# A change to a kernel

A Trainium2 kernel in raw Bass. Each change is traced through the code before it is run; then its result is given, and at the end why.

## The inputs

From the reference program:

~~~python
D_MODEL = 1024
BATCH = 1
SEQ = 256
DEPTH = 2
CHUNK = 64
Q_BLOCK = 128
PLE_DIM = 256
MLA_HEADS = 4
MLA_NOPE = 64
MLA_ROPE = 32
MLA_V = 64
MLA_Q_RANK = 192
MLA_KV_RANK = 128
ROPE_THETA = 10000.0
DIFF_HEADS = 4
DIFF_QK = 64
DIFF_V = 2 * DIFF_QK
SB_HEADS = 4
SB_D = 64
REL_BUCKETS = 32
REL_MAX_DIST = 128
N_EXPERTS = 16
N_GROUPS = 4
EXPERTS_PER_GROUP = N_EXPERTS // N_GROUPS
TOP_K = 2
D_EXPERT = 512
MLA_IN = MLA_Q_RANK + MLA_KV_RANK + MLA_ROPE
DIFF_IN = 2 * DIFF_HEADS * 2 * DIFF_QK + DIFF_HEADS * DIFF_V
SB_IN = 3 * SB_HEADS * SB_D
D_IN = MLA_IN + DIFF_IN + SB_IN
D_MIX = MLA_HEADS * MLA_V + DIFF_HEADS * DIFF_V + SB_HEADS * SB_D
DEEPNORM_ALPHA = (2 * DEPTH) ** 0.25
DEEPNORM_BETA = (8 * DEPTH) ** -0.25
EPS = 1e-5
NEG_INF = -1e30
N_META = 16
GRID_W = 64
BLOCK = 128
FRONT_PAD = BLOCK - N_META
EPS_2 = 1e-6
D_FF = 4 * D_MODEL
A_HEADS = 4
A_DK = 128
A_DV = 128
A_CHUNK = 64
A_CONV = 5
A_QKW = A_HEADS * A_DK
A_VW = A_HEADS * A_DV
B_HEADS = 8
B_KV = 2
def setup_inputs(seed=0):
    out = dict(first_inputs(seed))
    for name, value in second_inputs(seed + 1).items():
        if name != "x":
            out[name + "_2"] = value
    return out
def setup_inputs(seed=0):
    import zlib
    import numpy as np
    out = dict(_drawn_inputs(seed))
    spreads = {}
    factors = {'mla_q_norm': 8.0,
     'mla_kv_norm': 4.355,
     'attn_norm_g_2': 3.746,
     'a_out_norm_g_2': 6.909,
     'b_q_norm_g_2': 8.0,
     'b_k_norm_g_2': 8.0,
     'b_sink_2': 8.0,
     'c_q_norm_g_2': 8.0,
     'c_k_norm_g_2': 8.0}
    for name, (base, spread) in spreads.items():
        noise = np.random.default_rng([zlib.crc32(name.encode()), seed]).standard_normal(out[name].shape)
        drawn = base * np.exp(spread * noise) if base else spread * noise
        out[name] = __import__('jax').numpy.asarray(drawn.astype(out[name].dtype))
    for name, factor in factors.items():
        out[name] = (out[name] * factor).astype(out[name].dtype)
    return out
~~~

## The kernel

This version passes the check below. Parts that the changes do not touch are left out, as marked.

~~~python
import concourse.bass as bass
from concourse import mybir
from contextlib import ExitStack
import numpy as np
import math
F32 = mybir.dt.float32
I32 = mybir.dt.int32
ALU = mybir.AluOpType
ACT = mybir.ActivationFunctionType
AX = mybir.AxisListType
P = 128
DM = 1024
KC = DM // P
S = 256
NT = S // P
DEPTH = 2
CHUNK = 64
PLE = 256
NEG = -1e30
EPS = 1e-5
ALPHA = float((2 * DEPTH) ** 0.25)
MLA_H, MLA_NOPE, MLA_ROPE, MLA_V, MLA_QR, MLA_KVR = 4, 64, 32, 64, 192, 128
MLA_QK = MLA_NOPE + MLA_ROPE
HALF = MLA_ROPE // 2
MLA_IN = MLA_QR + MLA_KVR + MLA_ROPE
DIFF_H, DIFF_QK, DIFF_V = 4, 64, 128
DIFF_W = DIFF_H * 2 * DIFF_QK
SB_H, SB_D = 4, 64
SB_W = SB_H * SB_D
COL_DQ = MLA_IN
COL_DK = COL_DQ + DIFF_W
COL_DV = COL_DK + DIFF_W
COL_SQ = COL_DV + DIFF_H * DIFF_V
COL_SV = COL_SQ + 2 * SB_W
NE, NG, EPG, DE = 16, 4, 4, 512
FC = DE // P
CAP = 64
ROUNDS = S // CAP
JOBS = NE + 1
TWO_PI_PARTS = (6.28125, 0.0019350051879882812, 3.019916050561733e-07)
PI_IN = 3.1415925
T5_EDGES = [(14, -90), (13, -63), (12, -45), (11, -31), (10, -22), (9, -15), (8, -11)] \
    + [(b, -b) for b in range(7, -1, -1)] \
    + [(16 + n, n) for n in range(1, 9)] + [(25, 12), (26, 16), (27, 23), (28, 32), (29, 46), (30, 64), (31, 91)]
NEDGE = len(T5_EDGES)
N_META, GRID_W, LEVELS = 16, 64, 7
NT2 = NT + 1
LT = S + N_META
EPS2 = 1e-6
D_FF = 4 * DM
A_H, A_D, A_CONV = 4, 128, 5
A_W = A_H * A_D
NA = 3 * A_H
B_H, B_KV, B_HD, B_WIN = 8, 2, 64, 128
B_QW, B_KVW = B_H * B_HD, B_KV * B_HD
C_H, C_KV, C_HD = 8, 2, 128
C_QW, C_KVW = C_H * C_HD, C_KV * C_HD
GRP = 4
CONV_IN = LT + A_CONV - 1
BA = 4 * A_H
KVB = BA + 2 * B_KVW
TOKP = NT2 * P
def rows(t):
    return P if t < NT else N_META
def cols(t):
    return slice(t * P, t * P + rows(t))
def const_tables():
    parts, at, n = [], {}, 0
    def add(name, a):
        nonlocal n
        a = np.asarray(a, np.float32)
        if a.ndim == 1:
            a = np.tile(a[None], (P, 1))
        at[name] = (n, a.shape[1])
        parts.append(a)
        n += a.shape[1]
# ... lines 77 to 87 left out
    add("iota_desc", np.tile(NE - np.arange(NE), NT))
# ... lines 89 to 92 left out
        half, blk = r >> lev & 1, r >> (lev + 1)
# ... lines 94 to 115 left out
EDGE_BUCKETS = [b for b, _ in sorted(T5_EDGES, key=lambda x: x[1])]
NSLOT = 6
SLOT_W = 4096
def program(nc, A, out):
    ctx = ExitStack()
    with ctx:
        def sb(name, n, dt=F32):
            return ctx.enter_context(nc.sbuf_tensor(name, [P, n], dt))
        def sem(name):
            return ctx.enter_context(nc.semaphore(name))
        ps = ctx.enter_context(nc.psum_tensor("ps", [P, 8, 512], F32))
        ring = sb("ring", NSLOT * SLOT_W)
        consts = sb("consts", CONST1)
        h_t = sb("h", 3 * DM)
        hT_t = sb("hT", KC * 272)
        y_t = sb("y", NT * DM)
        ln_par = sb("ln_par", 2 * DM)
        bias_t = sb("bias", DIFF_H * 384)
        arena = sb("arena", 14000)
        small = sb("small", 754)
        prm = sb("prm", MLA_QR + MLA_KVR + DIFF_V + 4 * DIFF_QK)
        ones = sb("ones", P)
        small2 = sb("small2", 671)
        def C(name):
            a, n = CAT[name]
            if a < CONST1:
                return consts[:, a:a + n]
            return ln_par[:, a - CONST1:a - CONST1 + n] if a < CONST2 else bias_t[:, a - CONST2:a - CONST2 + n]
        ident = C("ident")
        h = h_t[:, :].rearrange("p (t d) -> p t d", d=DM)
        hT = hT_t[:, 0:KC * S].rearrange("p (k s) -> p k s", s=S)
        y = y_t[:, :].rearrange("p (t d) -> p t d", d=DM)
        ln_g, ln_b = ln_par[:, 0:DM], ln_par[:, DM:2 * DM]
        bias = bias_t[:, :].rearrange("p (h w) -> p h w", h=DIFF_H)
        def slot(n, k):
            w = SLOT_W // k
            return ring[:, n * SLOT_W:(n + 1) * SLOT_W].rearrange("p (k w) -> p k w", w=w)
        def view(a, n, **kw):
            v = arena[:, a:a + n]
            if kw:
                pat = kw.pop("pat")
                v = v.rearrange(pat, **kw)
            return v
# ... lines 159 to 177 left out
        pick = [view(2048 + i * NT * CAP, NT * CAP, pat="p (t s) -> p t s", t=NT) for i in range(2)]
        pick_gate = [view(2304 + i * NT * CAP, NT * CAP, pat="p (t s) -> p t s", t=NT) for i in range(2)]
        pick_gateT = [view(2560 + i * NT * P, NT * P, pat="p (t s) -> p t s", t=NT)[0:CAP] for i in range(2)]
        xT = [view(3072 + i * KC * CAP, KC * CAP, pat="p (k s) -> p k s", k=KC) for i in range(2)]
        sil = view(4096, DE)[0:CAP]
        hid = view(4608, DE)[0:CAP]
        zero_f = view(5376, 256)
        zeros = zero_f.bitcast(mybir.dt.bfloat16)
        hidT = view(5120, FC * CAP, pat="p (f s) -> p f s", f=FC)
        got = view(9472, DM)[0:CAP]
        ple_sig = view(6144, NT * DM, pat="p (t d) -> p t d", d=DM)
        p_tok = view(8192, NT * PLE, pat="p (t d) -> p t d", d=PLE)
# ... lines 190 to 194 left out
        def tiny(n):
            a = free[0]
            free[0] += n
            return small[:, a:a + n]
# ... lines 199 to 205 left out
        mx, nm, sm, rs = tiny(16), tiny(16), tiny(16), tiny(16)
# ... lines 207 to 242 left out
        WORK2 = 2 * SLOT_W
        def work(a, n, **kw):
            v = ring[:, WORK2 + a:WORK2 + a + n]
            if kw:
                v = v.rearrange(kw.pop("pat"), **kw)
            return v
        def heads(v):
            return v.rearrange("p (h d) -> p h d", h=4)
        U_ = [[heads(work((2 * t + d) * 512, 512)) for d in range(2)] for t in range(NT2)]
        QKT = [[heads(work(3072 + (2 * t + d) * 512, 512)) for d in range(2)] for t in range(NT2)]
        AT = [heads(work(6144 + d * 2048, 512)) for d in range(2)]
        T_ = [heads(work(6656 + d * 2048, 512)) for d in range(2)]
        X_ = [heads(work(7168 + d * 2048, 512)) for d in range(2)]
        BT = [heads(work(7680 + d * 2048, 512)) for d in range(2)]
# ... lines 257 to 278 left out
        def tiny2(n):
            a = free2[0]
            free2[0] += n
            return small2[:, a:a + n]
# ... lines 283 to 295 left out
        ROW = 8 + 8 + A_D + 2 * B_HD + 8 + 2 * C_HD
        o_ = [0]
        def row_par(n):
            a = o_[0]
            o_[0] += n
            return prm[:, a:a + n]
# ... lines 302 to 330 left out
        slot_full = [sem(f"slot_full{i}") for i in range(NSLOT)]
# ... lines 332 to 358 left out
        picked_ready, rank_mm, crowd_ready = sem("picked_ready"), sem("rank_mm"), sem("crowd_ready")
        sel_ready, xg_mm, xg_ev, tr_mm, tr_ev = (sem(n) for n in ("sel_ready", "xg_mm", "xg_ev", "tr_mm", "tr_ev"))
        gu_mm, sil_ev, hid_ev, ht_mm, ht_ev = (sem(n) for n in ("gu_mm", "sil_ev", "hid_ev", "ht_mm", "ht_ev"))
        dn_mm, got_ev, sum_done = sem("dn_mm"), sem("got_ev"), sem("sum_done")
        out_done = sem("out_done")
        MOE_TURNS = NE // 2
        FF_TURNS = D_FF // 512 // 2
        AB_GROUPS = [(s, j, None, P) for s in range(3) for j in range(4)] \
            + [(s, None, t, n) for s, n in ((3, A_W), (4, B_QW), (5, KVB)) for t in range(NT2)]
        NAB = len(AB_GROUPS)
        AB_LAST = [max(i for i, g in enumerate(AB_GROUPS) if g[0] == s) + 1 for s in range(6)]
        C_GROUPS = [(4, t, 0) for t in range(NT)] + [(5, t, 512) for t in range(NT)] + [(0, t, C_QW) for t in range(NT2)]
        NCG = len(C_GROUPS)
        UNITS = [(t, d) for t in (2, 0, 1) for d in range(2)]
        LEVEL_STEPS = [(t, lev, d) for t in (2, 0, 1) for lev in range(1, 4 if t == 2 else LEVELS) for d in range(2)]
        SCAN = [(s, d, ((2, 0, 1), (1, 0, 2))[d][s]) for s in range(3) for d in range(2)]
        def last_level(t, lev):
            return lev == (3 if t == 2 else LEVELS - 1)
        ATT = [[(t, g) for t in range(NT2) for g in range(B_KV)], [(t, g) for t in range(NT) for g in range(C_KV)]]
        ATT_BASE = [0, len(ATT[0])]
# ... lines 379 to 385 left out
        FF_BASE = [ff_full, ff_full2]
        FF_TILES = [NT2, NT]
        FF_N = [LT, S]
        block = ctx.enter_context(nc.Block())
        U_GROUPS = [(0, None, t, MLA_IN) for t in range(NT)] \
# ... lines 391 to 393 left out
        NU = len(U_GROUPS)
        U_LAST = [max(i for i, g in enumerate(U_GROUPS) if g[0] == s) + 1 for s in range(6)]
        W_COLS = [(0, MLA_IN), (COL_DQ, DIFF_W), (COL_DK, DIFF_W), (COL_DV, 512), (COL_SQ, 2 * SB_W), (COL_SV, SB_W)]
        def rounds(eng, l, one_round, spare):
            eng.wait_ge(crowd_ready, l + 1)
            crowded = eng.value_load(crowd[0:1, 0:1].bitcast(I32), min_val=0, max_val=1)
            one_round(l * ROUNDS, 0)
            with eng.If(crowded == 1):
                with eng.Fori(1, ROUNDS) as r:
                    one_round(r + l * ROUNDS, r)
            with eng.Else():
                eng.drain()
                for s, n in spare:
                    eng.sem_inc(s, n * (ROUNDS - 1))
        @block.sync
        def _(sp):
            sp.dma_start(consts[:, :], A["consts"][:, 0:CONST1]).then_inc(const_load, 16)
            def wait_last_experts(l, n):
                last = l * ROUNDS * NE + NE - 2 + n // 3
                if n % 3 < 2:
                    sp.wait_ge(gu_mm, last + 1)
                else:
                    sp.wait_ge(dn_mm, 2 * last + 2)
            for l in range(DEPTH):
                for i, (c0, n) in enumerate(W_COLS):
# ... lines 419 to 422 left out
                    if i == 0:
                        o = KC * MLA_IN
                        sp.dma_start(ring[:, o:o + 384], A["mla_w_uq"][l, 0:P, :]).then_inc(slot_full[i], 16)
                        sp.dma_start(ring[0:MLA_QR - P, o + 384:o + 768], A["mla_w_uq"][l, P:MLA_QR, :]).then_inc(slot_full[i], 16)
                        sp.dma_start(ring[:, o + 768:o + 1280], A["mla_w_ukv"][l]).then_inc(slot_full[i], 16)
                for half in range(2):
                    if half == 0:
                        sp.wait_ge(mq_mm, 4 * (l + 1))
                    sp.wait_ge(u_mm, NU * l + U_LAST[half])
                    sp.dma_start(slot(half, KC), A["w_o"][l].rearrange("(k p) n -> p k n", p=P)[:, :, half * 512:half * 512 + 512]).then_inc(slot_full[half], 16)
                for half in range(2):
                    sp.wait_ge(u_mm, NU * l + U_LAST[2 + half])
                    sp.dma_start(slot(2 + half, KC), A["ple_gate"][l].rearrange("(k p) n -> p k n", p=P)[:, :, half * 512:half * 512 + 512]).then_inc(slot_full[2 + half], 16)
                sp.wait_ge(u_mm, NU * l + U_LAST[4])
                sp.dma_start(ring[:, 4 * SLOT_W:4 * SLOT_W + 2 * DM].rearrange("p (k n) -> p k n", n=DM),
# ... lines 438 to 440 left out
                for d in range(2):
                    for j, (name, k) in enumerate((("w_gate", KC), ("w_up", KC), ("w_down", FC))):
                        n = 3 * d + j
                        sp.wait_ge(*first_free[n])
                        sp.dma_start(slot(n, k), A[name][l, d].rearrange("(k p) n -> p k n", p=P)).then_inc(slot_full[n], 16)
                def expert_loads(R, r, first):
                    with sp.Fori(first, MOE_TURNS) as i:
                        for d in range(2):
                            for j, (name, k) in enumerate((("w_gate", KC), ("w_up", KC), ("w_down", FC))):
                                n = 3 * d + j
                                if j < 2:
                                    sp.wait_ge(gu_mm, i * 2 + R * NE + (d - 1))
                                else:
                                    sp.wait_ge(dn_mm, i * 4 + R * (2 * NE) + (2 * d - 2))
                                src = A[name][l].rearrange("e (k p) n -> e p k n", p=P)[bass.ds(i * 2 + d, 1)].rearrange("e p k n -> (e p) k n")
                                sp.dma_start(slot(n, k), src).then_inc(slot_full[n], 16)
                expert_loads(l * ROUNDS, 0, 1)
                sp.wait_ge(crowd_ready, l + 1)
                crowded = sp.value_load(crowd[0:1, 0:1].bitcast(I32), min_val=0, max_val=1)
                with sp.If(crowded == 1):
                    with sp.Fori(1, ROUNDS) as r:
                        expert_loads(r + l * ROUNDS, r, 0)
                    sp.wait_ge(dn_mm, 2 * NE * ROUNDS * (l + 1))
                with sp.Else():
                    for n in range(NSLOT):
                        sp.wait_ge(slot_full[n], fullm(l, n) + 16 * (MOE_TURNS - 1))
                        sp.sem_inc(slot_full[n], 16 * MOE_TURNS * (ROUNDS - 1))
            def cols_of(name, c0, n):
                return A[name].rearrange("(k p) n -> p k n", p=P)[:, :, c0:c0 + n]
            ab_cols = [0, A_W, 2 * A_W, 3 * A_W, 4 * A_W + BA]
            for i, c0 in enumerate(ab_cols):
                wait_last_experts(DEPTH - 1, i)
                sp.dma_start(slot(i, KC), cols_of("w_in_ab", c0, 512)).then_inc(slot_full[i], 16)
            wait_last_experts(DEPTH - 1, 5)
            w5 = ring[:, 5 * SLOT_W:5 * SLOT_W + KC * KVB].rearrange("p (k n) -> p k n", n=KVB)
            sp.dma_start(w5[:, :, 0:BA], cols_of("w_in_ab", 4 * A_W, BA)).then_inc(slot_full[5], 16)
            sp.dma_start(w5[:, :, BA:KVB], cols_of("w_in_ab", 4 * A_W + BA + B_QW, 2 * B_KVW)).then_inc(slot_full[5], 16)
            for half in range(2):
                sp.wait_ge(ab_mm, AB_LAST[half])
                sp.dma_start(slot(half, KC), cols_of("w_out_ab", half * 512, 512)).then_inc(slot_full[half], 16)
            def ff_load(L, j, n, d):
                if n % 2 == 0:
                    src = A["w_ff1"][L].rearrange("(k p) n -> p k n", p=P)[:, :, bass.ds(j * 512, 512)]
                    sp.dma_start(slot(2 * d, KC), src).then_inc(slot_full[2 * d], 16)
                else:
                    src = A["w_ff2"][L].rearrange("(j k p) n -> j p k n", p=P, k=4)[bass.ds(j, 1)].rearrange("j p k n -> (j p) k n")
                    sp.dma_start(slot(2 * d + 1, 4), src).then_inc(slot_full[2 * d + 1], 16)
            for L in range(DEPTH):
                if L == 0:
# ... lines 490 to 492 left out
                    for half in range(2):
                        sp.dma_start(slot(4 + half, KC), cols_of("w_qkv_c", half * 512, 512)).then_inc(slot_full[4 + half], 16)
                    sp.wait_ge(wo_mm, 3)
                    ff_load(L, 0, 0, 0)
                    sp.wait_ge(wo_mm, 6)
                    ff_load(L, 0, 1, 0)
                else:
# ... lines 500 to 503 left out
                    for half in range(2):
                        sp.wait_ge(c_mm, NT * (half + 1))
                        sp.dma_start(slot(4 + half, KC), cols_of("w_out_c", half * 512, 512)).then_inc(slot_full[4 + half], 16)
                    sp.wait_ge(c_mm, NCG)
                    ff_load(L, 0, 0, 0)
# ... lines 509 to 522 left out
        def _(pool):
            pool.memset(eps2, EPS2)
            pool.memset(ones[:, :], 1.0).then_inc(setup_done, 1)
        @block.tensor
        def _(pe):
            def mm(o, lhsT, rhs, a, z):
                return pe.matmul(o, lhsT, rhs, start=a, stop=z)
            def to_feature_major(src, n):
                for g in range(4):
                    t, c0 = g // 2, 4 * (g % 2)
                    for j in range(4):
                        ins = pe.transpose(ps[:, g, j * P:(j + 1) * P], src[:, t, (c0 + j) * P:(c0 + j + 1) * P], ident)
                    ins.then_inc(hT_mm, 1)
                pe.wait_ge(hT_ev, 4 * (n + 1))
# ... lines 537 to 539 left out
            for l in range(DEPTH):
# ... lines 541 to 564 left out
                for t in range(NT):
                    mm(ps[:, t, 0:384], cqT[:, 0, t * P:(t + 1) * P], ring[:, o:o + 384], True, False)
                    mm(ps[:, t, 0:384], cqT[0:MLA_QR - P, 1, t * P:(t + 1) * P], ring[0:MLA_QR - P, o + 384:o + 768], False, True).then_inc(mq_mm, 1)
                for t in range(NT):
                    mm(ps[:, 2 + t, :], ckT[:, t * P:(t + 1) * P], ring[:, o + 768:o + 1280], True, True).then_inc(mq_mm, 1)
                pe.wait_ge(u_ev, NU * (l + 1))
                pe.wait_ge(mla_q, l + 1)
# ... lines 572 to 581 left out
                def probs_times_v(n, t, src, v, dvw, out_bank):
                    for b in range(t + 1):
                        for hd in range(4):
                            ins = pe.transpose(ps[:, 6 + b, hd * P:(hd + 1) * P], src[:, hd, b * P:(b + 1) * P], ident)
                    ins.then_inc(pT_mm, 1)
                    pe.wait_ge(pT_ev, n + 1)
                    for hd in range(4):
                        for b in range(t + 1):
                            ins = mm(ps[:, out_bank, hd * dvw:(hd + 1) * dvw], pT[:, b, hd, :], v(b, hd), b == 0, b == t)
                    ins.then_inc(o_mm, 1)
# ... lines 592 to 681 left out
                def gather(d, G):
                    pe.wait_ge(sel_ready, G)
                    for c in range(KC):
                        for t in range(NT):
                            ins = mm(ps[:, 4, c * CAP:(c + 1) * CAP], h[:, t, c * P:(c + 1) * P], pick[d][:, t, :], t == 0, t == NT - 1)
                    ins.then_inc(xg_mm, 1)
                def transpose_pick(d):
                    for t in range(NT):
                        ins = pe.transpose(ps[0:CAP, 7, t * P:(t + 1) * P], pick_gate[d][:, t, :], ident)
                    ins.then_inc(tr_mm, 1)
                def expert_round(R, r):
                    gather(0, R * JOBS + 1)
                    transpose_pick(0)
                    with pe.Fori(0, MOE_TURNS) as i:
                        for d in range(2):
                            wg, wu, wd = slot(3 * d, KC), slot(3 * d + 1, KC), slot(3 * d + 2, FC)
                            pe.wait_ge(xg_ev, i * 2 + R * JOBS + (d + 1))
                            pe.wait_ge(tr_ev, i * 2 + R * JOBS + (d + 1))
                            for j, w in enumerate((wg, wu)):
                                pe.wait_ge(slot_full[3 * d + j], i * 16 + r * (16 * MOE_TURNS) + fullm(l, 3 * d + j))
                                for k in range(KC):
                                    ins = mm(ps[0:CAP, 6 + j, :], xT[d][:, k, :], w[:, k, :], k == 0, k == KC - 1)
                            ins.then_inc(gu_mm, 1)
                            gather(1 - d, i * 2 + R * JOBS + (d + 2))
                            pe.wait_ge(hid_ev, i * 2 + R * NE + (d + 1))
                            for f in range(FC):
                                ins = mm(ps[:, 6, f * CAP:(f + 1) * CAP], hid[:, f * P:(f + 1) * P], ident[0:CAP, 0:CAP], True, True)
                            ins.then_inc(ht_mm, 1)
                            transpose_pick(1 - d)
                            pe.wait_ge(slot_full[3 * d + 2], i * 16 + r * (16 * MOE_TURNS) + fullm(l, 3 * d + 2))
                            pe.wait_ge(ht_ev, i * 2 + R * NE + (d + 1))
                            for half in (1, 0):
                                if half == 0:
                                    pe.wait_ge(xg_ev, i * 2 + R * JOBS + (d + 2))
                                for f in range(FC):
                                    ins = mm(ps[0:CAP, 4 + half, :], hidT[:, f, :], wd[:, f, half * 512:half * 512 + 512], f == 0, f == FC - 1)
                                ins.then_inc(dn_mm, 1)
                            for half in (1, 0):
                                pe.wait_ge(got_ev, i * 4 + R * (2 * NE) + (2 * d + 2 - half))
                                for t in range(NT):
                                    mm(ps[:, 2 * t + half, :], pick_gateT[d][:, t, :], got[:, half * 512:half * 512 + 512], False, False)
                    pe.wait_ge(tr_ev, R * JOBS + JOBS)
                rounds(pe, l, expert_round, ((xg_mm, JOBS), (tr_mm, JOBS), (gu_mm, NE), (ht_mm, NE), (dn_mm, 2 * NE)))
                for g in range(4):
                    mm(ps[:, g, :], zeros[:, 0:P], zeros[:, 0:512], False, True).then_inc(sum_done, 1)
            def normed_T(n, hn):
                for t in range(NT2):
                    pe.wait_ge(un_ready, NT2 * n + t + 1)
                    for c in range(KC):
                        b, o = (2 * t + c // 4, (c % 4) * P) if t < NT else (4, c * N_META)
                        ins = pe.transpose(ps[:, b, o:o + rows(t)], un[0:rows(t), t, c * P:(c + 1) * P], ident[0:rows(t), 0:rows(t)])
                        if t == NT and c == KC - 1 or t < NT and c % 4 == 3:
                            ins.then_inc(uT_mm, 1)
                pe.wait_ge(uT_ev, 5 * (n + 1))
# ... lines 736 to 751 left out
                def score(i):
                    t, g = steps[i]
                    if i > 0:
                        pe.wait_ge(s2_ready, base + i)
                    for hd in range(GRP):
                        ins = mm(ps[0:tile_rows(t), hd, 0:LT], q(t, g, hd), k(g), True, True)
                    ins.then_inc(s2_mm, 1)
# ... lines 759 to 946 left out
        def _(act):
            chain = [0]
            def link(ins):
                ins.then_inc(act_chain, 1)
                chain[0] += 1
                act.wait_ge(act_chain, chain[0])
            def copy(o, i, scale=1.0):
                return act.activation(o, i, ACT.Copy, scale=scale)
# ... lines 955 to 958 left out
            def load_prm(l):
                o = 0
                for name, n in (("mla_q_norm", MLA_QR), ("mla_kv_norm", MLA_KVR), ("diff_subln", DIFF_V),
                                ("diff_lambda_q1", 64), ("diff_lambda_k1", 64), ("diff_lambda_q2", 64), ("diff_lambda_k2", 64)):
                    act.dma_start(prm[:, o:o + n], A[name][l].partition_broadcast(P)).then_inc(prm_load, 16)
                    o += n
            def load_ln(n):
                l, which = n // 2, n % 2 + 1
                act.dma_start(ln_g, A[f"ln{which}_g"][l].partition_broadcast(P)).then_inc(ln_load, 16)
                act.dma_start(ln_b, A[f"ln{which}_b"][l].partition_broadcast(P)).then_inc(ln_load, 16)
            def feature_major(n):
                for g in range(4):
                    t, c0 = g // 2, 4 * (g % 2)
                    act.wait_ge(hT_mm, 4 * n + g + 1)
                    copy(hT[:, c0:c0 + 4, t * P:(t + 1) * P], ps[:, g, :].rearrange("p (c s) -> p c s", c=4)).then_inc(hT_ev, 1)
            load_prm(0)
            load_ln(0)
# ... lines 976 to 978 left out
            for l in range(DEPTH):
# ... lines 980 to 1009 left out
                def prob_T(n, t):
                    act.wait_ge(pT_mm, n + 1)
                    for b in range(t + 1):
                        ins = copy(pT[:, b, :, :].rearrange("p h q -> p (h q)"), ps[:, 6 + b, :])
                    ins.then_inc(pT_ev, 1)
# ... lines 1015 to 1041 left out
                for t in range(NT):
                    act.wait_ge(sbo_mm, 2 * l + t + 1)
                    copy(y[:, t, DM - SB_W:DM], ps[:, t, 0:SB_W]).then_inc(sbo_ev, 1)
                feature_major(3 * l + 1)
                act.wait_ge(prm_used, l + 1)
# ... lines 1047 to 1061 left out
                    act.activation(ple_sig[:, t, half * 512:half * 512 + 512], ps[:, g, :], ACT.Sigmoid).then_inc(ple_ev, 1)
                def gathered(d, G):
                    act.wait_ge(xg_mm, G)
                    copy(xT[d].rearrange("p k s -> p (k s)"), ps[:, 4, :]).then_inc(xg_ev, 1)
                def expert_round(R, r):
                    gathered(0, R * JOBS + 1)
                    with act.Fori(0, MOE_TURNS) as i:
                        for d in range(2):
                            act.wait_ge(gu_mm, i * 2 + R * NE + (d + 1))
                            act.activation(sil, ps[0:CAP, 6, :], ACT.Silu).then_inc(sil_ev, 1)
                            gathered(1 - d, i * 2 + R * JOBS + (d + 2))
                            act.wait_ge(ht_mm, i * 2 + R * NE + (d + 1))
                            copy(hidT.rearrange("p f s -> p (f s)"), ps[:, 6, 0:FC * CAP]).then_inc(ht_ev, 1)
                            for half in (1, 0):
                                act.wait_ge(dn_mm, i * 4 + R * (2 * NE) + (2 * d + 2 - half))
                                copy(got[:, half * 512:half * 512 + 512], ps[0:CAP, 4 + half, :]).then_inc(got_ev, 1)
                rounds(act, l, expert_round, ((xg_ev, JOBS), (sil_ev, NE), (ht_ev, NE), (got_ev, 2 * NE)))
                if l + 1 < DEPTH:
                    act.wait_ge(ln_used, 2 * l + 2)
                    load_ln(2 * l + 2)
# ... lines 1082 to 1088 left out
            def squares(n):
                for t in range(NT2):
                    link(act.activation(sq_junk, h[:, t, :], ACT.Square, scale=DM ** -0.5, accum_out=ss2[:, t:t + 1]))
                act.activation(tA[:, 0:1], ss2[:, 0:1], ACT.Copy).then_inc(sq_done, 1)
            def to_yT(n, tiles):
                for t in range(tiles):
                    for half in range(2 if t < NT else 1):
                        i = n + 2 * t + half
                        act.wait_ge(yT_mm, i + 1)
                        if t < NT:
                            ins = copy(uT[:, 4 * half:4 * half + 4, cols(t)], ps[:, 2 * t + half, :].rearrange("p (c s) -> p c s", c=4))
                        else:
                            ins = copy(uT[:, :, cols(t)], ps[:, 4, 0:KC * N_META].rearrange("p (c s) -> p c s", c=KC))
                        ins.then_inc(yT_ev, 1)
            def attend(which, probs, pTs, tile_rows):
                steps, base = ATT[which], ATT_BASE[which]
                def exps(i):
                    t, g = steps[i]
                    r = tile_rows(t)
                    act.wait_ge(s2_ready, base + i + 1)
                    if which == 0:
                        act.activation(sk2[0:r, 4 * i:4 * i + 4], sk2[0:r, 4 * i:4 * i + 4], ACT.Exp)
                    for hd in range(GRP):
                        c = 4 * i + hd
                        ins = act.activation(probs[i % 2][0:r, hd, :], probs[i % 2][0:r, hd, :], ACT.Exp,
                                             bias=nm2[0:r, c:c + 1], accum_out=sm2[0:r, c:c + 1])
                    ins.then_inc(s2_exp, 1)
# ... lines 1116 to 1187 left out
            def feed_forward(L):
                n = FF_N[L]
                act.wait_ge(h_ready, (6, 16)[L])
                squares(2 * L + 1)
                with act.Fori(0, FF_TURNS) as i:
                    for d in range(2):
                        act.wait_ge(f1_ev, i * 8 + (32 * L + 4 * d + 4))
                        for f in range(4):
                            act.wait_ge(f1_mm, i * 8 + (32 * L + 4 * d + f + 1))
                            act.activation(rl[d][:, f, 0:n], ps[:, f, 0:n], ACT.Relu).then_inc(f1_relu, 1)
# ... lines 1198 to 1215 left out
        def _(dve):
            chain = [0]
            def link(ins):
                ins.then_inc(dve_chain, 1)
                chain[0] += 1
                dve.wait_ge(dve_chain, chain[0])
            def tt(o, a, b, op):
                return dve.tensor_tensor(o, a, b, op)
            def ts(o, a, s1, s2, op0, op1=ALU.bypass):
                return dve.tensor_scalar(o, a, s1, s2, op0, op1)
            def stt(o, a, s, b, op0, op1, acc=None):
                return dve.scalar_tensor_tensor(o, a, s, b, op0, op1, accum_out=acc)
            def rsqrt(o, x, n):
                a, xh = rs_a[:, 0:n], rs_xh[:, 0:n]
                link(ts(o.bitcast(I32), x.bitcast(I32), 1, None, ALU.logical_shift_right))
                link(ts(o.bitcast(I32), o.bitcast(I32), -1.0, float(0x5F3759DF), ALU.mult, ALU.add))
                link(ts(xh, x, -0.5, None, ALU.mult))
                for _ in range(4):
                    link(tt(a, o, o, ALU.mult))
                    link(tt(a, a, xh, ALU.mult))
                    link(stt(o, a, 1.5, o, ALU.add, ALU.mult))
# ... lines 1237 to 1269 left out
                        ins = stt(bias[:, hd, :], ge[d], delta_t[:, bass.ds(e * 8 + (4 * d + hd), 1)], bias[:, hd, :], ALU.mult, ALU.add)
                    ins.then_inc(edge_step, 1)
                    dve.wait_ge(edge_step, e * 4 + (3 + 2 * d))
            for l in range(DEPTH):
                lam_init = 0.8 - 0.6 * math.exp(-0.3 * l)
                dve.wait_ge(prm_load, 16 * 7 * (l + 1))
                link(ts(g_sub, g_sub, 1.0 - lam_init, None, ALU.mult))
# ... lines 1277 to 1293 left out
                def rotate(o1, o2, x1, x2, cos, sin, tmp):
                    link(tt(tmp, x2, sin, ALU.mult))
                    link(tt(o1, x1, cos, ALU.mult))
                    link(tt(o1, o1, tmp, ALU.subtract))
                    link(tt(tmp, x1, sin, ALU.mult))
                    link(tt(o2, x2, cos, ALU.mult))
                    return tt(o2, o2, tmp, ALU.add)
# ... lines 1301 to 1340 left out
                for t in range(NT):
# ... lines 1342 to 1344 left out
                    for m in range(2):
# ... lines 1346 to 1349 left out
                        link(dve.tensor_reduce(mx[:, c], prob[m][t], AX.X, ALU.max))
                    ts(nm[:, 8 * t:8 * t + 8], mx[:, 8 * t:8 * t + 8], -1.0, None, ALU.mult).then_inc(s_ready, 1)
                for t in range(NT):
                    r = rs[:, 8 * t:8 * t + 8]
# ... lines 1354 to 1376 left out
                dve.wait_ge(z_sum, l + 1)
                tt(zm, zm, ps[:, 4:8, 0:384], ALU.subtract).then_inc(z_arg, 1)
                def layer_norm(n, add):
                    dve.wait_ge(ln_load, 32 * (n + 1))
# ... lines 1381 to 1395 left out
                def mixed(t, half):
                    dve.wait_ge(mix_mm, 4 * l + 2 * half + t + 1)
                    return ps[:, 4 + 2 * half + t, :]
# ... lines 1399 to 1455 left out
                link(dve.tensor_reduce(crowd[:, 1:2], ps[:, 7, NT * NE:NT * NE + NE], AX.X, ALU.max))
                ts(crowd[:, 0:1].bitcast(I32), crowd[:, 1:2], float(CAP), None, ALU.is_gt).then_inc(crowd_ready, 1)
                def select(d, col, r):
                    a, _ = CAT["iota"]
                    iota = consts[:, bass.ds(r * CAP + a, CAP)]
                    for t in range(NT):
                        own = slot_of[:, bass.ds(col + t * JOBS, 1)]
                        ts(pick[d][:, t, :], iota, own, None, ALU.is_equal)
                        ins = ts(pick_gate[d][:, t, :], iota, own, gate_w[:, bass.ds(col + t * JOBS, 1)], ALU.is_equal, ALU.mult)
                    ins.then_inc(sel_ready, 1)
                def transposed(d, G):
                    dve.wait_ge(tr_mm, G)
                    dve.tensor_copy(pick_gateT[d].rearrange("p t s -> p (t s)"), ps[0:CAP, 7, 0:NT * P]).then_inc(tr_ev, 1)
                def expert_round(R, r):
                    select(0, 0, r)
                    transposed(0, R * JOBS + 1)
                    with dve.Fori(0, MOE_TURNS) as i:
                        for d in range(2):
                            select(1 - d, i * 2 + (d + 1), r)
                            dve.wait_ge(sil_ev, i * 2 + R * NE + (d + 1))
                            tt(hid, sil, ps[0:CAP, 7, :], ALU.mult).then_inc(hid_ev, 1)
                            transposed(1 - d, i * 2 + R * JOBS + (d + 2))
                rounds(dve, l, expert_round, ((sel_ready, JOBS), (hid_ev, NE), (tr_ev, JOBS)))
                for g in range(4):
                    dve.wait_ge(sum_done, 4 * l + g + 1)
                    t, half = g // 2, g % 2
# ... lines 1482 to 1501 left out
            def add_tiles(tiles, wait, bank):
                for half in range(2):
                    for t in range(tiles):
                        wait(half, t)
                        c = slice(half * 512, half * 512 + 512)
                        r = rows(t)
                        tt(h[0:r, t, c], h[0:r, t, c], ps[0:r, bank(half, t), :], ALU.add).then_inc(h_ready, 1)
# ... lines 1509 to 1543 left out
            def rsqrt2(o, x, n):
                a, xh = tA[:, 0:n], tB[:, 0:n]
                link(ts(o.bitcast(I32), x.bitcast(I32), 1, None, ALU.logical_shift_right))
                link(ts(o.bitcast(I32), o.bitcast(I32), -1.0, float(0x5F3759DF), ALU.mult, ALU.add))
                link(ts(xh, x, -0.5, None, ALU.mult))
                for _ in range(4):
                    link(tt(a, o, o, ALU.mult))
                    link(tt(a, a, xh, ALU.mult))
                    link(stt(o, a, 1.5, o, ALU.add, ALU.mult))
            def head_norm(o, x, g_, junk, n, d, r, ss, rst):
                shape = [r, n, d]
                link(tt(junk, x, x, ALU.mult))
                link(dve.tensor_reduce(ss[0:r, :], junk, AX.X, ALU.add))
                link(ts(ss, ss, 1.0 / d, EPS2, ALU.mult, ALU.add))
                rsqrt2(rst, ss, n)
                link(tt(x, x, rst[0:r, :].unsqueeze(2).to_broadcast(shape), ALU.mult))
                link(tt(o, x, g_[0:r, :].unsqueeze(1).to_broadcast(shape), ALU.mult))
# ... lines 1561 to 1624 left out
            link(dve.tensor_copy(gcl, ps[:, 0, 0:48]))
            tt(edec, gcl[:, 24:48], gcl[:, 0:24], ALU.subtract).then_inc(gc_copy, 1)
            step = 0
            shape4 = [P, A_H, P]
            incl = [C("tri_le").unsqueeze(1).to_broadcast(shape4), C("tri_ge").unsqueeze(1).to_broadcast(shape4)]
            eye = ident.unsqueeze(1).to_broadcast(shape4)
            def level_mask(lev, d):
                return C(f"level{lev}_{'fwd' if d == 0 else 'bwd'}").unsqueeze(1).to_broadcast(shape4)
# ... lines 1633 to 1667 left out
            for i, (s, d, t) in enumerate(SCAN):
                c = slice(t * 8 + d * 4, t * 8 + d * 4 + 4)
                def bc(x):
                    return x[:, c].unsqueeze(2).to_broadcast(shape4)
                O = heads(oacc[:, t, :])
# ... lines 1673 to 1719 left out
            def add_tiles_back(L):
                for t in range(FF_TILES[L]):
                    for half in range(2):
                        dve.wait_ge(back_mm, 6 * L + 2 * t + half + 1)
                        c = slice(half * 512, half * 512 + 512)
                        r = rows(t)
                        tt(h[0:r, t, c], h[0:r, t, c], ps[0:r, 2 * t + half, :], ALU.add).then_inc(h_ready, 1)
# ... lines 1727 to 1732 left out
            def axial(o, x, t, n, r):
                xe = x.rearrange("p h (d two) -> p h d two", two=2)
                oe = o.rearrange("p h (d two) -> p h d two", two=2)
                c, s = (a[0:r, t, :].unsqueeze(1).to_broadcast([r, n, 64]) for a in (cos_a, sin_a))
                link(rotate(oe[:, :, :, 0], oe[:, :, :, 1], xe[:, :, :, 0], xe[:, :, :, 1], c, s, crt[0:r, 0:n, :]))
# ... lines 1738 to 1753 left out
def full0(l):
    return slot_count(0, l) + 64
def slot_count(n, l):
    per = 16 * (NE // 2) * ROUNDS + 16 + (48 if n == 0 else 0) + (16 if n < 5 else 0)
    return l * per
def full(l, n):
    return slot_count(n, l) + 16
def fullx(l, n):
    return slot_count(n, l) + (64 if n == 0 else 16) + 16
def fullm(l, n):
    return slot_count(n, l) + (64 if n == 0 else 16) + (16 if n < 5 else 0) + 16
_NAMES = ["x", "p", "positions", "w_in", "mla_q_norm", "mla_w_uq", "mla_kv_norm", "mla_w_ukv", "diff_lambda_q1",
          "diff_lambda_k1", "diff_lambda_q2", "diff_lambda_k2", "diff_subln", "rel_bias", "w_o", "ln1_g", "ln1_b",
          "router_w", "router_b", "w_gate", "w_up", "w_down", "ple_proj", "ple_gate", "ln2_g", "ln2_b"]
def kernel(**inputs):
# ... lines 1769 to 1788 left out
    args = {n[3:]: nc.dram_tensor(n, a.shape, mybir.dt.from_np(a.dtype), kind="ExternalInput").ap() for n, a in arrays.items()}
    o = nc.dram_tensor("out", (S, DM), F32, kind="ExternalOutput").ap()
# ... lines 1791 to 1794 left out
~~~

## The check

Each version is built for the chip and then run in the instruction-level simulator with its race detector on. The run must end, and the outputs must be finite and agree with the reference within bounds. A version can fail by a data race, a semaphore race, a deadlock, NaN or inf, wrong values, a read of memory that it has not written, or a refusal by the build. The simulator fills memory that was never written with NaN and refuses most reads of bytes that still belong to an earlier tile. The race detector takes semaphore waits and drains, with what follows from them, as order. Queue order serves between TensorE's matmuls and transposes, except in the row-tile case below; on another engine it does not order a compute instruction's write after an earlier compute instruction's read, whatever the distance. It also counts as data races, when nothing orders them, two engines on one PSUM bank and 32-partition quadrant, reads included; two matmuls from different row tiles of one tiling mode into one bank and quadrant; and two Pool instructions in which different Q7 cores both read or both write the same 16 partitions, the cores being counted from each operand's start partition. A wait on an engine's compute instruction covers its earlier compute instructions. Most reads of SBUF or PSUM bytes last written under another tensor's name are refused, padding included.

## Change 1, to the kernel above

~~~diff
--- before.py
+++ after.py
@@ -4,6 +4,7 @@
 import numpy as np
 import math
 F32 = mybir.dt.float32
+F32R = mybir.dt.float32r
 I32 = mybir.dt.int32
 ALU = mybir.AluOpType
 ACT = mybir.ActivationFunctionType
@@ -37,6 +38,9 @@
 CAP = 64
 ROUNDS = S // CAP
 JOBS = NE + 1
+UNIT = 1024
+UNITS_E = 12
+HI_BUFS = 4
 TWO_PI_PARTS = (6.28125, 0.0019350051879882812, 3.019916050561733e-07)
 PI_IN = 3.1415925
 T5_EDGES = [(14, -90), (13, -63), (12, -45), (11, -31), (10, -22), (9, -15), (8, -11)] \
@@ -123,15 +127,18 @@
             return ctx.enter_context(nc.sbuf_tensor(name, [P, n], dt))
         def sem(name):
             return ctx.enter_context(nc.semaphore(name))
+        def sb_pair(name, n):
+            at = (nc.sbuf_base + 31) // 32 * 32
+            return sb(name, n), nc.alloc_sbuf_tensor_at(name + "_r", [P, n], F32R, offset=at)
         ps = ctx.enter_context(nc.psum_tensor("ps", [P, 8, 512], F32))
-        ring = sb("ring", NSLOT * SLOT_W)
+        ring, ring_r = sb_pair("ring", NSLOT * SLOT_W)
         consts = sb("consts", CONST1)
         h_t = sb("h", 3 * DM)
-        hT_t = sb("hT", KC * 272)
-        y_t = sb("y", NT * DM)
+        hT_t, hT_r = sb_pair("hT", KC * 272)
+        y_t, y_r = sb_pair("y", NT * DM)
         ln_par = sb("ln_par", 2 * DM)
         bias_t = sb("bias", DIFF_H * 384)
-        arena = sb("arena", 14000)
+        arena, arena_r = sb_pair("arena", 14000)
         small = sb("small", 754)
         prm = sb("prm", MLA_QR + MLA_KVR + DIFF_V + 4 * DIFF_QK)
         ones = sb("ones", P)
@@ -150,8 +157,8 @@
         def slot(n, k):
             w = SLOT_W // k
             return ring[:, n * SLOT_W:(n + 1) * SLOT_W].rearrange("p (k w) -> p k w", w=w)
-        def view(a, n, **kw):
-            v = arena[:, a:a + n]
+        def view(a, n, of=arena, **kw):
+            v = of[:, a:a + n]
             if kw:
                 pat = kw.pop("pat")
                 v = v.rearrange(pat, **kw)
@@ -178,12 +185,24 @@
         pick = [view(2048 + i * NT * CAP, NT * CAP, pat="p (t s) -> p t s", t=NT) for i in range(2)]
         pick_gate = [view(2304 + i * NT * CAP, NT * CAP, pat="p (t s) -> p t s", t=NT) for i in range(2)]
         pick_gateT = [view(2560 + i * NT * P, NT * P, pat="p (t s) -> p t s", t=NT)[0:CAP] for i in range(2)]
-        xT = [view(3072 + i * KC * CAP, KC * CAP, pat="p (k s) -> p k s", k=KC) for i in range(2)]
+        XW = KC * CAP
+        xT_hi, xT_lo = ([view(a + i * XW, XW, of=arena_r, pat="p (k s) -> p k s", k=KC) for i in range(2)] for a in (3072, 11840))
+        xT_hi_f = [view(3072 + i * XW, XW) for i in range(2)]
         sil = view(4096, DE)[0:CAP]
         hid = view(4608, DE)[0:CAP]
         zero_f = view(5376, 256)
         zeros = zero_f.bitcast(mybir.dt.bfloat16)
-        hidT = view(5120, FC * CAP, pat="p (f s) -> p f s", f=FC)
+        hidT_hi, hidT_lo = (view(a, FC * CAP, of=arena_r, pat="p (f s) -> p f s", f=FC) for a in (5120, 5632))
+        hidT_hi_f = view(5120, FC * CAP)
+        w_hi = [(hT_r, y_r)[i // 2][:, (i % 2) * UNIT:(i % 2 + 1) * UNIT].rearrange("p (k n) -> p k n", k=2) for i in range(HI_BUFS)]
+        w_hi_f = [(hT_t, y_t)[i // 2][:, (i % 2) * UNIT:(i % 2 + 1) * UNIT].rearrange("p (k n) -> p k n", k=2) for i in range(HI_BUFS)]
+        def unit(of, d, q):
+            n = 3 * d + q // 4
+            v = of[:, n * SLOT_W:(n + 1) * SLOT_W]
+            if q < 8:
+                return v.rearrange("p (k n) -> p k n", k=KC)[:, 2 * (q % 4):2 * (q % 4) + 2, :]
+            half, f = 1 - (q - 8) // 2, 2 * (q % 2)
+            return v.rearrange("p (k n) -> p k n", k=FC)[:, f:f + 2, half * 512:half * 512 + 512]
         got = view(9472, DM)[0:CAP]
         ple_sig = view(6144, NT * DM, pat="p (t d) -> p t d", d=DM)
         p_tok = view(8192, NT * PLE, pat="p (t d) -> p t d", d=PLE)
@@ -359,6 +378,7 @@
         picked_ready, rank_mm, crowd_ready = sem("picked_ready"), sem("rank_mm"), sem("crowd_ready")
         sel_ready, xg_mm, xg_ev, tr_mm, tr_ev = (sem(n) for n in ("sel_ready", "xg_mm", "xg_ev", "tr_mm", "tr_ev"))
         gu_mm, sil_ev, hid_ev, ht_mm, ht_ev = (sem(n) for n in ("gu_mm", "sil_ev", "hid_ev", "ht_mm", "ht_ev"))
+        xg_hi, ht_hi, hi_ready, lo_ready, unit_used = (sem(n) for n in ("xg_hi", "ht_hi", "hi_ready", "lo_ready", "unit_used"))
         dn_mm, got_ev, sum_done = sem("dn_mm"), sem("got_ev"), sem("sum_done")
         out_done = sem("out_done")
         MOE_TURNS = NE // 2
@@ -689,18 +709,26 @@
                     for t in range(NT):
                         ins = pe.transpose(ps[0:CAP, 7, t * P:(t + 1) * P], pick_gate[d][:, t, :], ident)
                     ins.then_inc(tr_mm, 1)
+                def split_products(o, x_hi, x_lo, d, q, k0, n, i, R):
+                    pe.wait_ge(lo_ready, i * (2 * UNITS_E) + R * (NE * UNITS_E) + (d * UNITS_E + q + 1))
+                    hi, lo = w_hi[q % HI_BUFS], unit(ring_r, d, q)
+                    for j in range(2):
+                        k = k0 + j
+                        mm(o, x_hi[:, k, :], hi[:, j, :], k == 0, False)
+                        last = mm(o, x_lo[:, k, :], hi[:, j, :], False, False)
+                        if j == 1:
+                            last.then_inc(unit_used, 1)
+                        ins = mm(o, x_hi[:, k, :], lo[:, j, :], False, k == n - 1)
+                    return ins
                 def expert_round(R, r):
                     gather(0, R * JOBS + 1)
                     transpose_pick(0)
                     with pe.Fori(0, MOE_TURNS) as i:
                         for d in range(2):
-                            wg, wu, wd = slot(3 * d, KC), slot(3 * d + 1, KC), slot(3 * d + 2, FC)
                             pe.wait_ge(xg_ev, i * 2 + R * JOBS + (d + 1))
                             pe.wait_ge(tr_ev, i * 2 + R * JOBS + (d + 1))
-                            for j, w in enumerate((wg, wu)):
-                                pe.wait_ge(slot_full[3 * d + j], i * 16 + r * (16 * MOE_TURNS) + fullm(l, 3 * d + j))
-                                for k in range(KC):
-                                    ins = mm(ps[0:CAP, 6 + j, :], xT[d][:, k, :], w[:, k, :], k == 0, k == KC - 1)
+                            for q in range(8):
+                                ins = split_products(ps[0:CAP, 6 + q // 4, :], xT_hi[d], xT_lo[d], d, q, 2 * (q % 4), KC, i, R)
                             ins.then_inc(gu_mm, 1)
                             gather(1 - d, i * 2 + R * JOBS + (d + 2))
                             pe.wait_ge(hid_ev, i * 2 + R * NE + (d + 1))
@@ -708,20 +736,19 @@
                                 ins = mm(ps[:, 6, f * CAP:(f + 1) * CAP], hid[:, f * P:(f + 1) * P], ident[0:CAP, 0:CAP], True, True)
                             ins.then_inc(ht_mm, 1)
                             transpose_pick(1 - d)
-                            pe.wait_ge(slot_full[3 * d + 2], i * 16 + r * (16 * MOE_TURNS) + fullm(l, 3 * d + 2))
                             pe.wait_ge(ht_ev, i * 2 + R * NE + (d + 1))
-                            for half in (1, 0):
-                                if half == 0:
+                            for q in range(8, UNITS_E):
+                                if q == 10:
                                     pe.wait_ge(xg_ev, i * 2 + R * JOBS + (d + 2))
-                                for f in range(FC):
-                                    ins = mm(ps[0:CAP, 4 + half, :], hidT[:, f, :], wd[:, f, half * 512:half * 512 + 512], f == 0, f == FC - 1)
-                                ins.then_inc(dn_mm, 1)
+                                ins = split_products(ps[0:CAP, 5 - (q - 8) // 2, :], hidT_hi, hidT_lo, d, q, 2 * (q % 2), FC, i, R)
+                                if q % 2 == 1:
+                                    ins.then_inc(dn_mm, 1)
                             for half in (1, 0):
                                 pe.wait_ge(got_ev, i * 4 + R * (2 * NE) + (2 * d + 2 - half))
                                 for t in range(NT):
                                     mm(ps[:, 2 * t + half, :], pick_gateT[d][:, t, :], got[:, half * 512:half * 512 + 512], False, False)
                     pe.wait_ge(tr_ev, R * JOBS + JOBS)
-                rounds(pe, l, expert_round, ((xg_mm, JOBS), (tr_mm, JOBS), (gu_mm, NE), (ht_mm, NE), (dn_mm, 2 * NE)))
+                rounds(pe, l, expert_round, ((xg_mm, JOBS), (tr_mm, JOBS), (gu_mm, NE), (ht_mm, NE), (dn_mm, 2 * NE), (unit_used, NE * UNITS_E)))
                 for g in range(4):
                     mm(ps[:, g, :], zeros[:, 0:P], zeros[:, 0:512], False, True).then_inc(sum_done, 1)
             def normed_T(n, hn):
@@ -1062,20 +1089,29 @@
                     act.activation(ple_sig[:, t, half * 512:half * 512 + 512], ps[:, g, :], ACT.Sigmoid).then_inc(ple_ev, 1)
                 def gathered(d, G):
                     act.wait_ge(xg_mm, G)
-                    copy(xT[d].rearrange("p k s -> p (k s)"), ps[:, 4, :]).then_inc(xg_ev, 1)
+                    copy(xT_hi[d].rearrange("p k s -> p (k s)"), ps[:, 4, :]).then_inc(xg_hi, 1)
                 def expert_round(R, r):
                     gathered(0, R * JOBS + 1)
                     with act.Fori(0, MOE_TURNS) as i:
                         for d in range(2):
+                            def high_part(q):
+                                if q % 4 == 0:
+                                    n = 3 * d + q // 4
+                                    act.wait_ge(slot_full[n], i * 16 + r * (16 * MOE_TURNS) + fullm(l, n))
+                                act.wait_ge(unit_used, i * (2 * UNITS_E) + R * (NE * UNITS_E) + (d * UNITS_E + q + 1))
+                                copy(w_hi[q % HI_BUFS], unit(ring, d, q)).then_inc(hi_ready, 1)
+                            for q in range(UNITS_E - 1):
+                                high_part(q)
                             act.wait_ge(gu_mm, i * 2 + R * NE + (d + 1))
                             act.activation(sil, ps[0:CAP, 6, :], ACT.Silu).then_inc(sil_ev, 1)
+                            high_part(UNITS_E - 1)
                             gathered(1 - d, i * 2 + R * JOBS + (d + 2))
                             act.wait_ge(ht_mm, i * 2 + R * NE + (d + 1))
-                            copy(hidT.rearrange("p f s -> p (f s)"), ps[:, 6, 0:FC * CAP]).then_inc(ht_ev, 1)
+                            copy(hidT_hi.rearrange("p f s -> p (f s)"), ps[:, 6, 0:FC * CAP]).then_inc(ht_hi, 1)
                             for half in (1, 0):
                                 act.wait_ge(dn_mm, i * 4 + R * (2 * NE) + (2 * d + 2 - half))
                                 copy(got[:, half * 512:half * 512 + 512], ps[0:CAP, 4 + half, :]).then_inc(got_ev, 1)
-                rounds(act, l, expert_round, ((xg_ev, JOBS), (sil_ev, NE), (ht_ev, NE), (got_ev, 2 * NE)))
+                rounds(act, l, expert_round, ((xg_hi, JOBS), (sil_ev, NE), (ht_hi, NE), (got_ev, 2 * NE), (hi_ready, NE * UNITS_E)))
                 if l + 1 < DEPTH:
                     act.wait_ge(ln_used, 2 * l + 2)
                     load_ln(2 * l + 2)
@@ -1270,6 +1306,7 @@
                         ins = stt(bias[:, hd, :], ge[d], delta_t[:, bass.ds(e * 8 + (4 * d + hd), 1)], bias[:, hd, :], ALU.mult, ALU.add)
                     ins.then_inc(edge_step, 1)
                     dve.wait_ge(edge_step, e * 4 + (3 + 2 * d))
+            dve.memset(mx[:, 0:1], 0.0).then_inc(unit_used, HI_BUFS)
             for l in range(DEPTH):
                 lam_init = 0.8 - 0.6 * math.exp(-0.3 * l)
                 dve.wait_ge(prm_load, 16 * 7 * (l + 1))
@@ -1466,16 +1503,30 @@
                 def transposed(d, G):
                     dve.wait_ge(tr_mm, G)
                     dve.tensor_copy(pick_gateT[d].rearrange("p t s -> p (t s)"), ps[0:CAP, 7, 0:NT * P]).then_inc(tr_ev, 1)
+                def gathered_rest(d, G):
+                    dve.wait_ge(xg_hi, G)
+                    tt(xT_lo[d].rearrange("p k s -> p (k s)"), ps[:, 4, :], xT_hi_f[d], ALU.subtract).then_inc(xg_ev, 1)
                 def expert_round(R, r):
                     select(0, 0, r)
                     transposed(0, R * JOBS + 1)
+                    gathered_rest(0, R * JOBS + 1)
                     with dve.Fori(0, MOE_TURNS) as i:
                         for d in range(2):
-                            select(1 - d, i * 2 + (d + 1), r)
+                            def low_part(q):
+                                dve.wait_ge(hi_ready, i * (2 * UNITS_E) + R * (NE * UNITS_E) + (d * UNITS_E + q + 1))
+                                tt(unit(ring_r, d, q), unit(ring, d, q), w_hi_f[q % HI_BUFS], ALU.subtract).then_inc(lo_ready, 1)
+                            for q in range(UNITS_E - 1):
+                                if q == 4:
+                                    select(1 - d, i * 2 + (d + 1), r)
+                                low_part(q)
                             dve.wait_ge(sil_ev, i * 2 + R * NE + (d + 1))
                             tt(hid, sil, ps[0:CAP, 7, :], ALU.mult).then_inc(hid_ev, 1)
+                            low_part(UNITS_E - 1)
+                            gathered_rest(1 - d, i * 2 + R * JOBS + (d + 2))
+                            dve.wait_ge(ht_hi, i * 2 + R * NE + (d + 1))
+                            tt(hidT_lo.rearrange("p f s -> p (f s)"), ps[:, 6, 0:FC * CAP], hidT_hi_f, ALU.subtract).then_inc(ht_ev, 1)
                             transposed(1 - d, i * 2 + R * JOBS + (d + 2))
-                rounds(dve, l, expert_round, ((sel_ready, JOBS), (hid_ev, NE), (tr_ev, JOBS)))
+                rounds(dve, l, expert_round, ((sel_ready, JOBS), (hid_ev, NE), (tr_ev, JOBS), (xg_ev, JOBS), (ht_ev, NE), (lo_ready, NE * UNITS_E)))
                 for g in range(4):
                     dve.wait_ge(sum_done, 4 * l + g + 1)
                     t, half = g // 2, g % 2
~~~

### Trace

1. Hunks, in the diff's order.
- Constants: `F32R`, `UNIT`=1024, `UNITS_E`=12, `HI_BUFS`=4.
- `sb_pair`: `ring`, `hT`, `y` and `arena` each get a second SBUF tensor, `name + "_r"`, at the same offset, typed float32r.
- `view` takes `of`.
- Views: `xT` becomes `xT_hi` (arena_r 3072) and `xT_lo` (arena_r 11840). `hidT` becomes `hidT_hi` (5120) and `hidT_lo` (5632). `w_hi` lies in `hT_r`/`y_r`. The `_f` views name the same bytes through `arena`, `hT_t` and `y_t`. `unit` cuts the ring.
- Semaphores `xg_hi, ht_hi, hi_ready, lo_ready, unit_used`.
- TensorE: `split_products`, banks 4 to 7, slot_full waits gone.
- ScalarE: `high_part`, with `xg_hi` and `ht_hi` replacing `xg_ev` and `ht_ev`.
- VectorE: memset that raises `unit_used` by 4; `low_part`, `gathered_rest`, the hidT remainder; spare lists.

2. `sb_pair` space. `alloc_sbuf_tensor_at(..., offset=at)` names existing bytes, so nothing grows. `at` is taken before `sb(name, n)` and rounded up to 32. Every tensor is 4 bytes times its width. The two names cover the same bytes if the ordinary allocation uses that rounding, which the code assumes.

3. Unit geometry. For d=0, q=0, n=0: `unit` gives k 0..1 of 512 columns, 1024 elements. For q=7, n=1: k 6..7. For q=8, n=2: half=1, f=0..1. For q=11: half=0, f=2..3. The output `ps[0:CAP, 5 - (q - 8) // 2, :]` is bank 5 for q=8,9 and bank 4 for q=10,11, matching the old (1, 0) order. `w_hi` shape is [P,2,512], equal to the unit. Start is set only at k==0, on the first product; stop only on the last. Each matmul fills at most one bank.

4. Does `unit_used` let a buffer be overwritten early? VectorE gives 4. ScalarE waits q+1, so q=0..3 pass on the seed. q=4 needs 5, meaning unit 0 has been used. The increment sits on the x_lo·hi product at j=1, and only x_hi·lo follows, which does not read hi. Last trip i=7, d=1, q=11: 168+12+12=192, needing 188 increments from TensorE. At R=1 the wait for q=0 is 193, again four behind. The seed and TensorE's increments cannot be confused: TensorE's first increment follows lo_ready, which follows hi_ready, which follows the seeded wait. Closed.

5. Does the new chain lock up? ScalarE issues high parts 0..10 before `gu_mm`; q=10 needs unit 6 used, and gate/up units 0..7 do not need the later ones. After gu, q=11 needs unit 7, already done. VectorE does low parts 0..10, with `select` at q==4, then hid, then low 11. TensorE's gather(1-d) has its sel_ready before hid. `gathered_rest` waits xg_hi; ScalarE reaches that after q=11 without needing VectorE. Then hid_ev, ht_mm, ht_hi, ht_ev. Every wait has an earlier supplier. For w_down, q=8 waits slot_full, whose load waits on dn_mm of the previous expert on this slot. No cycle.

6. Removed TensorE waits on slot_full. ScalarE now waits at q%4==0, and hi_ready, then lo_ready carry that order to TensorE. A slot reload waits gu_mm or dn_mm, which follow TensorE's last read of the low parts and therefore both elementwise reads. Closed.

7. PSUM banks. Bank 4: ScalarE copies and raises xg_hi, then VectorE subtracts and raises xg_ev; TensorE writes bank 4 at q=10 only after `pe.wait_ge(xg_ev, ...)`. Bank 6: ht_hi, then VectorE, then ht_ev, which TensorE awaits before the down products and hence before the next gate. Bank 7: `tr_ev` is awaited at the top. No two engines meet in one bank and quadrant.

8. Overwriting hT and y. The first w_hi copy follows `gathered(0)`'s xg_mm; TensorE's gather waits sel_ready, so earlier TensorE and VectorE work is covered. Whether y or arena 11840..12863 holds a live value across the experts lies in lines left out, and no guess is made. The memset of `mx[:, 0:1]` is followed by many linked VectorE waits before the reduce.

9. Spare counts when not crowded: unit_used, hi_ready and lo_ready each gain 192·3, xg_hi and ht_hi keep JOBS and NE. These match the multipliers in the waits. Next layer R=4: wait 768+1; supplied 4+192+576=772, and units 0..3 of the new layer pass. Closed.

10. Operand legality and rounding. ScalarE and VectorE write SBUF tensors typed float32r, and all three product operands are typed float32r. hi plus lo with three products leaves a small remainder, so values are not a worry. The VectorE subtract has one PSUM input at most. The Trainium skill does not say more about float32r elementwise output.

11. Whose name do the bytes carry? The check refuses most reads of bytes last written under another tensor's name. TensorE reads `xT_hi`, `w_hi` and the low units through the `_r` tensors, which wrote them: agreed. VectorE's read of `unit(ring, d, q)` finds bytes last written by the DMA under `ring`: agreed, since the slot is reloaded before each use. Does the subtrahend agree? ScalarE writes `copy(xT_hi[d]..., ps[:, 4, :])` under `arena_r`. VectorE then reads `xT_hi_f[d]`, which is `view(3072 + i * XW, XW)` with the default `of=arena`. The last writer's name is `arena_r`, the reader's name is `arena`, and no write under `arena` comes between.

12. The same holds for the other two: `w_hi` is written under `hT_r`/`y_r` and read as `w_hi_f` under `hT`/`y`; `hidT_hi` is written under `arena_r` and read as `hidT_hi_f` under `arena`. `zeros`, by contrast, was a bitcast of one tensor, so it does not show that two names are accepted.

13. Weighing. Order, counts, banks and shapes close. The name mismatch of steps 11 and 12 happens on every schedule, first at `gathered_rest(0, R * JOBS + 1)` or `low_part(0)` of the first round in layer 0. By the check's rule the simulator should refuse that read. The doubt left is whether a deliberate second allocation at one offset counts as another tensor. The forecast is a refused read.

Verdict before the run: it reads memory that it has not written, or goes out of bounds (chance of passing: 33 in 100).

### Result

The version read memory that it had not written, or went out of bounds.

~~~text
RuntimeError: Attempt to read data for sbuf tensor arena (id: 16) accessed memory that's potentially conflicting with
  - arena_r_52 (line 132, 
~~~

## Trying a fix

Steps 11 and 12 found it: the refused read names `arena`, the conflicting writer `arena_r_52` from line 132; the message is cut after that. All three `_f` views need their writer's name, supplied by `.bitcast(F32)` on the `_r` tensors, leaving the float32r operands alone.

~~~diff
--- before.py
+++ after.py
@@ -188,5 +188,5 @@
         XW = KC * CAP
         xT_hi, xT_lo = ([view(a + i * XW, XW, of=arena_r, pat="p (k s) -> p k s", k=KC) for i in range(2)] for a in (3072, 11840))
-        xT_hi_f = [view(3072 + i * XW, XW) for i in range(2)]
+        xT_hi_f = [view(3072 + i * XW, XW, of=arena_r).bitcast(F32) for i in range(2)]
         sil = view(4096, DE)[0:CAP]
         hid = view(4608, DE)[0:CAP]
@@ -194,7 +194,7 @@
         zeros = zero_f.bitcast(mybir.dt.bfloat16)
         hidT_hi, hidT_lo = (view(a, FC * CAP, of=arena_r, pat="p (f s) -> p f s", f=FC) for a in (5120, 5632))
-        hidT_hi_f = view(5120, FC * CAP)
+        hidT_hi_f = view(5120, FC * CAP, of=arena_r).bitcast(F32)
         w_hi = [(hT_r, y_r)[i // 2][:, (i % 2) * UNIT:(i % 2 + 1) * UNIT].rearrange("p (k n) -> p k n", k=2) for i in range(HI_BUFS)]
-        w_hi_f = [(hT_t, y_t)[i // 2][:, (i % 2) * UNIT:(i % 2 + 1) * UNIT].rearrange("p (k n) -> p k n", k=2) for i in range(HI_BUFS)]
+        w_hi_f = [(hT_r, y_r)[i // 2][:, (i % 2) * UNIT:(i % 2 + 1) * UNIT].bitcast(F32).rearrange("p (k n) -> p k n", k=2) for i in range(HI_BUFS)]
         def unit(of, d, q):
             n = 3 * d + q // 4
~~~

Each high part is now written and read under one name, at unchanged addresses, and the subtraction still takes float32 operands. No count, wait or space total changes. The ring is loaded under `ring`, read there, then rewritten under `ring_r`; that holds if ownership is kept byte by byte, since the down units interleave in strided rows. A live value in `y` or the arena, in left-out lines, could be a hidden second fault. A pass is more likely than not. Chance of passing: 66 in 100.

The patched version passed the check.

The pass confirms that reading each high part through its writer's tensor satisfies the check, and that nothing in `y` or `arena` spoils the simulated outputs. It does not prove ownership byte by byte, nor each of the three changed lines alone. The patch only quiets the check: addresses, waits and arithmetic are as before (not run on a chip). It gives up no part of the change and no overlap.

## Why change 1 failed

The deciding rule is in the check's text: most reads of bytes last written under another tensor's name are refused, whatever the waits around them. Before the change `xT` and `hidT` were written and read through `arena` alone, and no view gave the experts' data a second name.

A chip reads the address, and the wait on `xg_hi` orders the pair, so only the checker objects.

The trace in hindsight. Step 11 decided it, matching writer against reader; step 12 extended it to `hidT_hi_f` and `w_hi_f`, both changed in the patched version. The recount of steps 4 and 9 agrees: 168+12+12=192 less the seed 4 gives 188, and 4+192+576=772 covers the waits 769 to 772 of the next layer's first four units.

Step 13 left two first readers open; the message's `arena` rules out `low_part(0)`, whose subtrahend is in `hT`. Its doubt whether a second allocation at one offset counts as another tensor is settled: it does.

Step 2 assumed the allocator's rounding, and step 8 left live values in `y` and `arena` to omitted lines; the patched version's pass shows no trouble from either in the simulator.

To carry over. When a change gives one SBUF range a second tensor name, list for each read the name of the last writer. Where the two names differ, read through the writer's tensor, with a bitcast if the dtype differs, since this check goes by name as well as by order.
